# A change to a kernel

A Trainium2 kernel in raw Bass. Each change is traced through the code before it is run; then its result is given, and at the end why.

## The inputs

From the reference program:

~~~python
D_MODEL = 1024
BATCH = 1
SEQ = 256
DEPTH = 2
CTX_LEN = 256
GRID_W = 64
N_MOD = 9
D_FF = 2816
NORM_EPS = 1e-6
RWKV_HEAD = 64
D_RWKV = 3 * D_MODEL // 4
RWKV_HEADS = D_RWKV // RWKV_HEAD
DECAY_RANK = 64
ICLR_RANK = 64
GATE_RANK = 128
DECAY_SCALE = 0.606531
GN_EPS = 64e-5
D_FOURIER = D_MODEL // 4
FOURIER_GROUPS = 4
FOURIER_GROUP = D_FOURIER // FOURIER_GROUPS
D_A_IN = 3 * D_RWKV + DECAY_RANK + ICLR_RANK + GATE_RANK
D_EVEN_IN = D_A_IN + D_FOURIER
D_MIX_EVEN = D_RWKV + D_FOURIER
D_CONV = 3 * D_MODEL // 4
CONV_WIDTH = 31
POOL_WIDTHS = (2, 4, 8, 16)
D_POOL = D_MODEL // 4
POOL_GROUP = D_POOL // len(POOL_WIDTHS)
D_ODD_IN = 2 * D_CONV + D_POOL
D_MIX_ODD = D_CONV + D_POOL
DN_ALPHA = (2.0 * DEPTH) ** 0.25
DN_BETA = (8.0 * DEPTH) ** -0.25
LN_EPS = 1e-5
RG_WIDTH = D_MODEL
RG_BLOCKS = 16
RG_BLOCK = RG_WIDTH // RG_BLOCKS
CONV_W = 4
RG_C = 8.0
GLA_HEADS = 4
GLA_DK = (D_MODEL // 2) // GLA_HEADS
GLA_DV = D_MODEL // GLA_HEADS
GLA_RANK = 16
MLA_V = 128
def setup_inputs(seed=0):
    out = dict(first_inputs(seed))
    for name, value in second_inputs(seed + 1).items():
        if name != "x":
            out[name + "_2"] = value
    return out
def setup_inputs(seed=0):
    import zlib
    import numpy as np
    out = dict(_drawn_inputs(seed))
    spreads = {}
    factors = {'ctx': 3.627,
     'c_ctx': 5.616,
     'e_k_k': 6.907,
     'e_gn_w': 6.038,
     'e_gn_b': 8.0,
     'o_conv_b': 8.0,
     'o_cnorm_g': 4.989,
     'o_pool_scale': 3.985,
     'mod_b_2': 4.684,
     'conv_b_2': 8.0,
     'rg_ba_2': 31.733,
     'rg_bx_2': 8.0,
     'gla_wa2_2': 3.402,
     'gla_ba_2': 8.0,
     'gla_norm_g_2': 8.0,
     'q_norm_g_2': 8.0,
     'kv_norm_g_2': 8.0}
    for name, (base, spread) in spreads.items():
        noise = np.random.default_rng([zlib.crc32(name.encode()), seed]).standard_normal(out[name].shape)
        drawn = base * np.exp(spread * noise) if base else spread * noise
        out[name] = __import__('jax').numpy.asarray(drawn.astype(out[name].dtype))
    for name, factor in factors.items():
        out[name] = (out[name] * factor).astype(out[name].dtype)
    return out
~~~

## The kernel

This version passes the check below. Parts that the changes do not touch are left out, as marked.

~~~python
from contextlib import ExitStack
import numpy as np
import concourse.bass as bass
from concourse import mybir
ALU = mybir.AluOpType
ACT = mybir.ActivationFunctionType
AX = mybir.AxisListType
F32 = mybir.dt.float32
I32 = mybir.dt.int32
P = 128
D = 1024
DT = D // P
S = 256
# ... lines 14 to 23 left out
HD = 64
# ... lines 25 to 43 left out
def constant_table():
    parts, at, n = [], {}, 0
    def add(name, a):
        nonlocal n
        full = np.zeros((P, a.shape[1]), np.float32)
        full[:a.shape[0]] = a
        parts.append(full)
        at[name] = (n, a.shape[1])
        n += a.shape[1]
    add("ident", np.eye(P))
# ... lines 54 to 56 left out
    a = 2 * np.pi * np.outer(np.arange(HD), np.arange(HD)) / HD
    four_c = np.concatenate([np.kron(np.eye(2), np.cos(a)), np.kron(np.eye(2), np.sin(a))], 1) / np.sqrt(S * HD)
    b = 2 * np.pi * (np.outer(np.arange(S), np.arange(S)) % S) / S
    four_n = np.concatenate([np.cos(b)[:P], np.cos(b)[P:], -np.sin(b)[:P], -np.sin(b)[P:]], 1)
# ... lines 61 to 68 left out
    i = np.arange(HD)
# ... lines 70 to 72 left out
    for name, sign, pick in (("strict", 1.0, lambda u: u), ("incl", 1.0, lambda u: u | eye), ("nincl", -1.0, lambda u: u | eye),
                             ("nblk", -1.0, lambda u: u & blk), ("noff", -1.0, lambda u: u & ~blk),
                             ("mblk", -1.0, lambda u: u.T & blk)):
        both = np.concatenate([pick(u) for u in up], 1)
        add(name, np.concatenate([both, both], 0) * sign)
    add("eye64", np.concatenate([np.eye(HD)] * 2, 0))
    reset = np.ones((P, S))
    reset[:, ::HD] = 0.0
    add("reset", reset)
    h = HD // 2
    rot = np.zeros((HD, HD))
    rot[np.arange(h) + h, np.arange(h)] = -1.0
    rot[np.arange(h), np.arange(h) + h] = 1.0
    add("rot", rot)
# ... lines 87 to 94 stand in the diff
    add("eps", np.tile(np.array([[1e-6, 64e-5, 1e-5 / ALPHA ** 2, 1e-5, 1.0, 0.0, np.pi / 2]]), (P, 1)))
    at["resident"] = (0, n)
    add("four_n", four_n)
    add("four_c", four_c)
    add("pool", np.concatenate(pool, 1))
    return np.concatenate(parts, 1).astype(np.float32), at
class Events:
# ... lines 102 to 106 left out
    def after(self, chunk, name):
        return self.first[chunk] + self.names[chunk].index(name) + 1
class Chain:
    def __init__(self, eng, sem):
        self.eng, self.sem, self.n = eng, sem, 0
# ... lines 112 to 118 left out
def build(nc, t, out, table_at, stop=None):
    stop = STOP if stop is None else stop
    with ExitStack() as ctx:
        def sb(name, shape, dt=F32):
            return ctx.enter_context(nc.sbuf_tensor(name, shape, dt))
        def sem(name):
            return ctx.enter_context(nc.semaphore(name))
        ncols = table_at["resident"][1]
        CT = sb("CT", [P, ncols])
        VEC = sb("VEC", [P, VEC_ROWS])
        X = sb("X", [P, 2, DT, S])
        Y = sb("Y", [P, DT, 2 * S])
        ARENA = sb("ARENA", [P, AR])
        W = [sb(f"W{i}", [P, SLOT]) for i in range(2)]
        ADAW = sb("ADAW", [P, 2, GROUP, D])
        CB = sb("CB", [P, 2, D])
        JUNK = sb("JUNK", [P, D])
        SIL = sb("SIL", [P, 2, 2 * S])
        RS = sb("RS", [P, 2 * S])
        MOD = sb("MOD", [P, 5, NMOD * DT])
        GS = sb("GS", [P, 2, DT])
        HG = sb("HG", [P, 2, DT])
        SC = sb("SC", [P, 2, DT])
        PSF = ctx.enter_context(nc.psum_tensor("PS", [P, 8 * 512], F32))
        PS = [PSF[:, 512 * i:512 * (i + 1)] for i in range(8)]
# ... lines 144 to 153 left out
        PIECES = 4
        def tab(name):
            a, n = table_at[name]
            return CT[:, a:a + n]
# ... lines 158 to 160 left out
        ident, ones = tab("ident"), tab("ones")
        eps = {e: tab("eps")[:, k:k + 1] for k, e in enumerate(("rms", "gn", "ln", "rms2", "one", "zero", "halfpi"))}
# ... lines 163 to 173 left out
        s_mm = sem("dense_tile_done")
        s_ev = sem("dense_tile_read")
# ... lines 176 to 219 left out
        def wide(c, kt, cols=2 * P):
            return wslot(c)[:, 0:kt * cols].rearrange("p (k n) -> p k n", k=kt)
# ... lines 222 to 242 left out
        YO, FO = X[:, 1, 0:RT], X[:, 1, RT:DT]
        MU = sb("MU", [P, 2, 20])
        OKA = sb("OKA", [P, RT])
        WC = sb("WC", [P, 2, RT, 2])
# ... lines 247 to 267 left out
        def qs(t):
            return slice(TQ * t, TQ * (t + 1))
        def half(g):
            return slice(g * HD, (g + 1) * HD)
        def bank(t, s, g=0):
# ... lines 273 to 282 left out
        def flat(t, s, g=0):
            return bank(t, s, g)[:, 0:TQ * P]
        def part(buf, t):
# ... lines 286 to 329 left out
        FRONT = [([18, 6, 7], [8, 9, 10, 11, 12, 13], [14, 15, 16, 17]),
# ... lines 331 to 383 left out
        def proj_pe(pe, mm, sec, rhs):
            idx = sec["t0"]
            for j, (src, tiles) in enumerate(sec["chunks"]):
                c = sec["w0"] + j
                pe.wait_ge(s_w[c % 2], 32 * (c // 2 + 1))
                kt, n_ = src.shape[1], src.shape[2]
                for q in tiles:
# ... lines 391 to 393 left out
                    for k in range(kt):
                        last = mm(PS[idx % 4][0:m_, 0:S], wide(c, kt, n_)[:, k, q * P:q * P + m_], x(k),
                                  start=(k == 0), stop=(k == kt - 1))
                    last.then_inc(s_mm, 1)
                    idx += 1
        def rwkv_scan_pe(pe, mm, seq):
            lat = seq == 1
            def products(t, s, turn, *pairs):
                for q in range(TQ * t, TQ * (t + 1)):
                    o = slice((q % TQ) * HD, (q % TQ + 1) * HD)
                    for k, (left, right) in enumerate(pairs):
                        for f in range(2):
                            c = slice(q * P + f * HD, q * P + (f + 1) * HD)
                            for g in range(2):
                                x = left(g, f, q) if callable(left) else left[half(g), c]
                                y = right(g, f, q) if callable(right) else right[half(g), c]
                                to = bank(t, s, g)[half(f), o] if turn else bank(t, s, f)[half(g), o]
                                last = mm(to, x, y, start=(k == 0), stop=(k == len(pairs) - 1))
                return last
            def keys(n, which):
# ... lines 414 to 416 left out
            def beside(t, s, left, n):
                for q in range(TQ * t, TQ * (t + 1)):
                    for d in range(2):
                        for g in range(2):
                            c = q * P + d * HD
                            o = (q % TQ) * P
                            if lat:
                                last = mm(bank(t, s, d)[half(g), o:o + P], left[half(g), c:c + HD], kr4(n)[half(g), q, :, d],
                                          start=True, stop=True)
                            else:
                                last = mm(bank(t, s, d)[half(g), o:o + HD], left[half(g), c:c + HD],
                                          kr4(n)[half(g), q, 0, d], start=True, stop=True)
                return last
            def first_b(t, n):
                pe.wait_ge(s_po[t], e_pool.after(n, "KBH"))
                for q in range(TQ * t, TQ * (t + 1)):
                    for d in range(2):
                        for g in range(2):
                            c = q * P + d * HD
                            o = (q % TQ) * P + d * HD
                            last = mm(bank(t, 1)[half(g), o:o + HD], kr4(n)[half(g), q, 0, d], BH[half(g), c:c + HD],
# ... lines 438 to 442 left out
            def turned(t, s, g, src):
                for q in range(TQ * t, TQ * (t + 1)):
                    last = nc.tensor.transpose(bank(t, s, g)[:, (q % TQ) * P:(q % TQ + 1) * P], src[:, q * P:(q + 1) * P],
                                               ident)
                return last
# ... lines 448 to 453 left out
            for n in range(n0, n0 + CH):
# ... lines 455 to 488 left out
                for t in range(NT):
# ... lines 490 to 492 left out
                    turned(t, 1, 0, KH)
                    turned(t, 1, 1, BH).then_inc(s_pp[t], 1)
                for t in range(NT):
# ... lines 496 to 500 left out
                    turned(t, 1, 0, VC).then_inc(s_pp[t], 1)
# ... lines 502 to 504 left out
                for t in range(NT):
                    pe.wait_ge(s_vd[t], e_dve.after(n, "TI"))
                    pe.wait_ge(s_va[t], e_act.after(n, "VT"))
                    products(t, 0, True, (keys(n, 0), MST), (AK, VT0)).then_inc(s_pp[t], 1)
# ... lines 509 to 515 left out
                for t in range(NT):
# ... lines 517 to 520 left out
                    if lat:
                        pe.wait_ge(s_vd[t], e_dve.after(n, "UU0"))
                        products(t, 0, False, (MST, keys(n, 1)), (VT0, ARK), (UU0, ARB[n % 2])).then_inc(s_pp[t], 1)
        def spread(mm, banks, done):
            for g, b in enumerate(banks):
# ... lines 526 to 528 left out
                last.then_inc(done, 1)
        def rwkv_pe(pe, mm, ph):
            m = mixers["rwkv"]
            pe.wait_ge(s_y, ph[2])
            for seq in range(2):
# ... lines 534 to 536 left out
                order = first + middle + last
# ... lines 538 to 579 left out
            for g in range(3):
                mm(PS[g][:, :], tab("half"), YO[:, 2 * g:2 * g + 2, :], start=True, stop=True).then_inc(s_pm, 1)
            pe.wait_ge(s_post, 3)
            for g in range(3):
                mm(PS[3 + g][:, :], tab("half"), PT1[:, 2 * g:2 * g + 2, :], start=True, stop=True).then_inc(s_pm, 1)
# ... lines 585 to 616 left out
        def rwkv_scan_act(act, A, seq):
            def exps(t, n):
                for d in range(2):
                    c = n % CH if d == 0 else CH - 1 - n % CH
                    ex, inc = (0, 1) if d == 0 else (1, 0)
                    end = inc + (HD - 1 if d == 0 else 0)
                    a = c * (HD + 1)
                    qf = Q_[d][:, qs(t)].rearrange("p m c e -> p m (c e)")
                    A(kr4(n)[:, qs(t), 0, d], qf[:, :, a + ex:a + ex + HD], ACT.Exp)
                    if seq == 1:
                        A(kr4(n)[:, qs(t), 1, d], qf[:, :, a + inc:a + inc + HD], ACT.Exp)
                    ins = A(WC[:, n % 2, qs(t), d], qf[:, :, a + end], ACT.Exp)
                ins.then_inc(s_ex[t], 1)
# ... lines 630 to 643 left out
            for n in range(n0, n0 + CH):
# ... lines 645 to 663 left out
                for t in range(NT):
                    act.wait_ge(s_pp[t], e_pe.after(n, "KBT"))
                    A(part(KHT, t), flat(t, 1, 0), ACT.Copy)
                    A(part(BHT, t), flat(t, 1, 1), ACT.Copy, scale=-1.0).then_inc(s_va[t], 1)
# ... lines 668 to 687 left out
        def rwkv_act(act, A, link, ph):
# ... lines 689 to 692 left out
            for seq in range(2):
# ... lines 694 to 696 left out
                def tile(f):
# ... lines 698 to 700 left out
                    if f >= 20:
                        A(U_[:, f - 20], ps, ACT.Copy).then_inc(s_ev, 1)
# ... lines 703 to 706 left out
                    A(target(f), ps, ACT.Copy, scale=MU[:, 0, f:f + 1]).then_inc(s_ev, 1)
                def up(i):
# ... lines 709 to 713 left out
                    A(SG[:, i % 2], PS[idx % 4][:, 0:S], ACT.Sigmoid, bias=vec("e_w0", i)).then_inc(s_ev, 1)
                    act.wait_ge(s_mm, idx + 2)
                    A(KA[d][:, q], PS[(idx + 1) % 4][:, 0:S], ACT.Sigmoid, bias=vec("e_a0", i)).then_inc(s_ev, 1)
# ... lines 717 to 745 left out
            A(CN, PS[3][0:2 * RT, 0:S], ACT.Sqrt, bias=eps["gn"][0:2 * RT], scale=1.0 / HD).then_inc(s_pa, 1)
            for tt in range(2):
                act.wait_ge(s_pm, 11 + tt)
                A(F1[:, tt], PS[1 + tt][:, :].rearrange("p (a b) -> p a b", a=2), ACT.Copy).then_inc(s_pa, 1)
            act.wait_ge(s_pm, 16)
            A(FO, PS[1][:, :].rearrange("p (a b) -> p a b", a=2), ACT.Copy).then_inc(s_pa, 1)
# ... lines 752 to 848 left out
        def rwkv_keys_pool(pool, seq):
# ... lines 850 to 852 left out
            order = [f for of in FRONT[seq] for f in of if f < 20]
            for i in range(2 * RT):
                d, q = divmod(i, RT)
                pool.wait_ge(s_ev, at["up", i] + 2)
                pool.wait_ge(s_shift, before + order.index(6 + q) + 2)
# ... lines 858 to 862 left out
        def rwkv_scan_pool(pool, seq):
# ... lines 864 to 868 left out
            def keys(t, n):
# ... lines 870 to 915 left out
        def rwkv_dve(dve, V, link, ph):
# ... lines 917 to 927 left out
            for seq in range(2):
# ... lines 929 to 963 left out
                for i, f in enumerate(last):
                    tile(f)
                    if i == 0:
                        dve.wait_ge(s_nr, seq + 1)
                        link(V.tensor_scalar(CN, CN, 1e-12, None, ALU.max))
                        V.reciprocal(CN, CN).then_inc(s_cn, 1)
# ... lines 970 to 991 left out
            V.reciprocal(CN, CN).then_inc(s_cn, 1)
# ... lines 993 to 1055 left out
        def conv_phases(layer):
# ... lines 1057 to 1087 left out
            def act1(act, A, link):
                def diagonals(f):
                    if f >= 3:
                        act.wait_ge(s_cp, f - 2)
                    for k in range(PTAPS):
                        last = A(DIAG[:, f % 3, k], ident, ACT.Copy, scale=vec("o_conv_w", CT_ * (VTAPS + k) + f))
                    last.then_inc(s_dg, 1)
                act.wait_ge(s_ev, sec["t0"])
                for f in range(3):
                    diagonals(f)
                for i in range(14):
# ... lines 1099 to 1101 left out
                    if i >= 12:
                        ins = A(PQ[:, i - 12], ps, ACT.Copy)
                    elif i % 4 < 2:
                        ins = A(UP[:, f, PAD:PAD + S], ps, ACT.Copy)
# ... lines 1106 to 1109 left out
                for par in range(2):
                    q = QM.rearrange("p t (g two c) -> p t g two c", g=2, two=2)
                    ins = A(q[:, :, :, par], PS[6 + par][:, 0:S].rearrange("p (t g c) -> p t g c", t=2, g=2), ACT.Copy)
                ins.then_inc(s_cz, 1)
                diagonals(3)
                act.wait_ge(s_cq, 2)
                for g in range(2):
                    ins = A(ZC[:, 6 + g], PS[5][:, g * S:(g + 1) * S], ACT.Copy, scale=vec("o_pool_scale", g))
                ins.then_inc(s_cz, 1)
                for f in range(4, CT_):
                    diagonals(f)
# ... lines 1121 to 1146 left out
            for i in range(3):
                two = slice(2 * i, 2 * i + 2)
# ... lines 1149 to 1174 left out
            def dve2(dve, V, link):
                dve.wait_ge(s_rs, n_rs)
                link(V.reciprocal(RS[:, 0:S], RS[:, 0:S]))
# ... lines 1178 to 1193 left out
        VTOK = X[:, 1].rearrange("p a b -> p (a b)").rearrange("p (t n) -> p t n", t=2)
        AF = ADAW[:, :, :, :].rearrange("p a b c -> p (a b c)")
        def spare(first, *shape):
            a = AF[:, first:first + int(np.prod(shape))]
            names = "abcd"[:len(shape)]
            return a.rearrange(f"p ({' '.join(names)}) -> p {' '.join(names)}", **dict(zip(names, shape)))
        RGW = spare(0, 2, DT, HD)
        WA2 = spare(1024, 512)
        QD, KI, KE = spare(1536, 4, S), spare(2560, 4, S), spare(3584, 4, S)
        KET = spare(4608, 2, 512)
        ZA = spare(5632, S)
        BC, DX = spare(6144, 4, S), spare(7168, 4, S)
        SCO = spare(7168, 4, 4, HD)
        RR = region(12312, [4, S])
        SPL = sb("SPL", [P, 5, DT])
        DEC = sb("DEC", [P, 4, 4])
# ... lines 1210 to 1239 left out
        def gla_phases(layer):
# ... lines 1241 to 1245 left out
            def pe(pe, mm):
# ... lines 1247 to 1257 left out
                for f in range(DT):
                    for g in range(2):
                        pe.wait_ge(s_ev, idx - 3)
                        for b in range(2):
                            h = slice(b * HD, (b + 1) * HD)
# ... lines 1263 to 1281 left out
                for h in range(4):
                    for c in range(4):
                        tok = slice(c * HD, (c + 1) * HD)
# ... lines 1285 to 1289 left out
                for tt in range(2):
                    for h in range(4):
                        last = nc.tensor.transpose(PS[idx % 4][:, h * P:(h + 1) * P], KE[:, h, tt * P:(tt + 1) * P],
                                                   ident)
# ... lines 1294 to 1296 left out
                for h in range(4):
                    for par in range(2):
                        pe.wait_ge(s_ev, idx - 3)
                        r = slice(par * HD, (par + 1) * HD)
# ... lines 1301 to 1306 left out
                for h in range(4):
                    for q in range(2):
                        pe.wait_ge(s_ev, idx - 3)
                        v = slice(h * S + q * P, h * S + (q + 1) * P)
# ... lines 1311 to 1330 left out
            def act(act, A, link):
                act.wait_ge(s_xr, n_sp)
                A(SPL[:, 1], SPL[:, 0], ACT.Exp, scale=-1.0).then_inc(s_ga, 1)
                act.wait_ge(s_ga, e_done)
                A(SPL[:, 2], SPL[:, 1], ACT.Ln, bias=eps["one"]).then_inc(s_ga, 1)
                idx = m["p1"]["t0"]
                for i in range(17):
                    act.wait_ge(s_mm, idx + 1)
                    b = PS[idx % 4][:, 0:S]
                    if i < 8:
                        A(XAP[:, i, 3:S + 3], b, ACT.Copy).then_inc(s_ev, 1)
                    elif i == 8:
                        A(ZA[0:16], b[0:16], ACT.Copy).then_inc(s_ev, 1)
                    elif i < 13:
                        A(QG[:, i - 9], b, ACT.Copy, scale=P ** -0.5).then_inc(s_ev, 1)
                    else:
                        A(KG[:, i - 13], b, ACT.Copy).then_inc(s_ev, 1)
                    idx += 1
                for h in range(4):
                    act.wait_ge(s_mm, idx + 1)
                    A(LA[:, h], PS[idx % 4][:, 0:S], ACT.Identity, bias=vec("gla_ba_2", h)).then_inc(s_ev, 1)
                    idx += 1
                for f in range(DT):
                    for g, (dst, name) in enumerate(((AR_, "rg_ba_2"), (AI, "rg_bx_2"))):
                        act.wait_ge(s_mm, idx + 1)
                        A(dst[:, f], PS[idx % 4][:, 0:S], ACT.Sigmoid, bias=vec(name, f)).then_inc(s_ev, 1)
                        idx += 1
                for i in range(24):
                    act.wait_ge(s_mm, idx + 1)
                    b = PS[idx % 4][:, 0:S]
                    if i < 8:
                        j, tt = i // 2, i % 2
                        A(VTOK[:, tt, j * S:(j + 1) * S], b, ACT.Copy).then_inc(s_ev, 1)
# ... lines 1364 to 1368 left out
                    if i == 0:
# ... lines 1370 to 1372 left out
                        A(DX, DX, ACT.Exp, scale=-1.0).then_inc(s_ga, 1)
                        act.wait_ge(s_ga, 4)
                        A(DX, DX, ACT.Ln, bias=eps["one"]).then_inc(s_ga, 1)
                    elif i == 2:
# ... lines 1377 to 1379 left out
                        A(AR_, AR_, ACT.Exp).then_inc(s_ga, 1)
# ... lines 1381 to 1383 left out
                    elif i == 7:
                        act.wait_ge(s_xr, n_be)
                        A(QD, BC, ACT.Exp)
                        A(KI, BC, ACT.Exp, scale=-1.0)
                        A(KE, DX, ACT.Exp).then_inc(s_ga, 1)
                        bc = BC.rearrange("p h (c e) -> p h c e", c=4)
                        A(DEC[:, :, :], bc[:, :, :, HD - 1], ACT.Exp).then_inc(s_ga, 1)
# ... lines 1391 to 1393 left out
                for g in range(2):
                    act.wait_ge(s_mm, idx + 1)
                    A(RR[:, 2 * g:2 * g + 2], PS[idx % 4][:, :].rearrange("p (a b) -> p a b", a=2), ACT.Sqrt,
                      bias=eps["rms2"], scale=1.0 / S).then_inc(s_ev, 1)
                    idx += 1
            def dve(dve, V, link):
# ... lines 1400 to 1408 left out
                link(V.reciprocal(SPL[:, 3], SPL[:, 3]))
# ... lines 1410 to 1435 left out
                link(V.reciprocal(YH, YH))
                say(V.scalar_tensor_tensor(TH, TH, 2.0, YH, ALU.mult, ALU.mult), n_th)
                for h in range(4):
                    ins = V.tensor_tensor_scan(BC[:, h], tab("reset"), LA[:, h], 0.0, ALU.mult, ALU.add)
# ... lines 1440 to 1461 left out
                for par in range(2):
                    r = slice(par * HD, (par + 1) * HD)
                    for h in range(4):
                        ins = V.scalar_tensor_tensor(sv[r, h, :, par], pv[r, h], 3.0e38,
                                                     tab("incl")[r, 0:HD].unsqueeze(1).to_broadcast([HD, 2, HD]), ALU.min,
# ... lines 1467 to 1487 left out
                link(V.reciprocal(RR, RR))
# ... lines 1489 to 1498 left out
        NH = 8
        CQ = region(0, [3, S])
        QN = region(768, [NH, S])
        KN = region(2816, [NH, S])
        QP = region(4864, [NH, S])
        QR = region(6912, [NH, S])
        KP = region(8960, [S])
        KPR = region(9216, [S])
        COS, SIN = region(9472, [S]), region(9728, [S])
# ... lines 1508 to 1524 stand in the diff
            m = dict(p1=proj([(w[:, :, 0:256], [0, 1]), (w[:, :, 256:448], [0, 1])]))
            m["nrm"] = count["t"]
            count["t"] += 2
            m["up"] = proj([(t["w_q_up_2"][0].rearrange("(k p) n -> p k n", p=P), list(range(16))),
                            (t["w_kv_up_2"][0].rearrange("(k p) n -> p k n", p=P), list(range(12)))])
            m["rot"] = count["t"]
            m["att"] = m["rot"] + 5
            count["t"] = m["att"] + 3 * NH
            wo = t["odd_w_out_2"][0].rearrange("(k p) n -> p k n", p=P)
            m["pout"] = proj([(wo[:, :, 256 * j:256 * (j + 1)], [0, 1]) for j in range(4)])
            m["t1"] = count["t"]
            def first(sp):
                sp.dma_start(POSI[:, :], t["positions_2"][0:1, :].to_broadcast([HD, S])).then_inc(s_pos, 16)
            m["p1"]["first"] = first
            m["phases"] = mla_phases
            return m
        def mla_phases(layer):
# ... lines 1542 to 1547 stand in the diff
                idx = m["nrm"]
                pe.wait_ge(s_ma, 1)
                pe.wait_ge(s_ev, idx)
                for g, tiles in enumerate(((0, 1), (2,))):
                    for q in tiles:
                        last = mm(PS[idx % 4][:, 0:S], ones, SQM[:, q], start=(q == tiles[0]), stop=(q == tiles[-1]))
                    last.then_inc(s_mm, 1)
# ... lines 1555 to 1562 left out
                for part, (off, m_) in enumerate(((0, P), (P, HD))):
                    for h in range(NH):
# ... lines 1565 to 1572 left out
                wk = wide(c, 1, 2048)[:, 0].rearrange("p (h two n) -> p h two n", h=NH, two=2)
                for h in range(NH):
# ... lines 1575 to 1584 left out
                for g in range(4):
                    pe.wait_ge(s_ev, idx - 3)
                    mm(PS[idx % 4][0:HD, :], tab("rot")[0:HD], QP[0:HD, 2 * g:2 * g + 2], start=True, stop=True)\
                        .then_inc(s_mm, 1)
                    idx += 1
                pe.wait_ge(s_ev, idx - 3)
                mm(PS[idx % 4][0:HD, 0:S], tab("rot")[0:HD], KP[0:HD], start=True, stop=True).then_inc(s_mm, 1)
                idx += 1
# ... lines 1593 to 1627 stand in the diff
                idx = m["p1"]["t0"]
                for i in range(4):
                    act.wait_ge(s_mm, idx + 1)
                    if i < 3:
                        A(CQ[:, i], PS[idx % 4][:, 0:S], ACT.Copy).then_inc(s_ev, 1)
                    else:
                        A(KP[0:HD], PS[idx % 4][0:HD, 0:S], ACT.Copy).then_inc(s_ev, 1)
# ... lines 1635 to 1637 left out
                for g in range(2):
                    act.wait_ge(s_mm, idx + 1)
                    A(ANG[:, g], PS[idx % 4][:, 0:S], ACT.Sqrt, bias=eps["rms2"], scale=1.0 / (256, 128)[g])\
                        .then_inc(s_ev, 1)
                    idx += 1
                for i in range(16):
                    act.wait_ge(s_mm, idx + 1)
                    if i < 8:
                        A(QN[:, i], PS[idx % 4][:, 0:S], ACT.Copy, scale=192 ** -0.5).then_inc(s_ev, 1)
                    else:
                        A(QP[0:HD, i - 8], PS[idx % 4][0:HD, 0:S], ACT.Copy, scale=192 ** -0.5).then_inc(s_ev, 1)
                    idx += 1
                for i in range(12):
                    act.wait_ge(s_mm, idx + 1)
                    if i < 8:
                        A(KN[:, i], PS[idx % 4][:, 0:S], ACT.Copy).then_inc(s_ev, 1)
                    else:
                        i -= 8
                        A(VM[:, i // 2, (i % 2) * 512:(i % 2 + 1) * 512], PS[idx % 4][:, :], ACT.Copy)\
                            .then_inc(s_ev, 1)
                    idx += 1
# ... lines 1659 to 1671 stand in the diff
                    dve.wait_ge(s_xr, k)
                dve.wait_ge(s_pos, 16)
                h64 = slice(0, HD)
                link(V.tensor_copy(SIN[h64], POSI[:, :]))
                link(V.tensor_scalar(SIN[h64], SIN[h64], tab("freq")[h64], None, ALU.mult))
                link(V.tensor_scalar(COS[h64], SIN[h64], 1.0 / TWO_PI, 12582912.0, ALU.mult, ALU.add))
# ... lines 1678 to 1686 left out
                link(V.reciprocal(ANG[:, 0:2], ANG[:, 0:2]))
# ... lines 1688 to 1697 left out
                    idx += 1
                dve.wait_ge(s_mm, idx + 1)
                V.tensor_tensor(KPR[h64], PS[idx % 4][h64, 0:S], SIN[h64], ALU.mult).then_inc(s_ev, 1)
                idx += 1
                dve.wait_ge(s_ev, idx)
                link(V.tensor_tensor(QP[h64], QP[h64], COS[h64].unsqueeze(1).to_broadcast([HD, NH, S]), ALU.mult))
# ... lines 1704 to 1738 stand in the diff
        few = [1, 0, 1, 1, 0, 1, 0, 1, 1, 0, 1] + [1] * 4
        F = [ffn(f1[0], d1[0], 2 * S, [2, 1, 1, 2, 1, 1, 2, 1, 1, 1, 1] + [3, 2, 2, 2], 0, 2, 0.5)]
        mixers["rwkv"] = rwkv_plan()
        F += [ffn(f2[0], d2[0], S, [1, 1, 0, 1, 1, 0, 1, 1, 0, 1, 1] + [1] * 4, 0, 8, 0.5),
              ffn(f1[1], d1[1], S, few, 1, 2, 0.5)]
        mixers["conv"] = conv_plan()
# ... lines 1745 to 1759 left out
        def add(kind, *args):
            phases.append((kind, *args))
# ... lines 1762 to 1764 left out
        def sum_squares(T, scale, e, centred=False):
            seqs = T // S
            for i in range(PIECES):
                ks = slice(DT // PIECES * i, DT // PIECES * (i + 1))
                add("squares", [X[:, s, ks] for s in range(seqs)], [SQ[:, ks, s * S:(s + 1) * S] for s in range(seqs)],
# ... lines 1770 to 1835 left out
        def _(sp):
            sp.dma_start(X[:, :, :, :].rearrange("p s k n -> p (s k n)"), t["xT"]).then_inc(s_x, 16)
# ... lines 1838 to 1848 left out
            def load_down(sec, j, u):
                c = sec["w0"] + PAIRS + u
                for g in range(2):
                    ks = slice(g * PAIRS, (g + 1) * PAIRS)
                    sp.dma_start(wide(c, FT)[:, ks], sec["down"][:, ks, bass.ds(j * (2 * P), 2 * P)])\
                      .then_inc(s_w[c % 2], 16)
            for sec in plan:
# ... lines 1856 to 1871 left out
                else:
                    if "first" in sec:
                        sec["first"](sp)
                    for j, (src, tiles) in enumerate(sec["chunks"]):
                        c = sec["w0"] + j
                        free(c)
                        kt, n = src.shape[1], src.shape[2]
                        ns = slice(0, n)
                        halves = [(slice(0, kt // 2), ns), (slice(kt // 2, kt), ns)] if kt > 1 else \
                            [(slice(0, 1), slice(0, n // 2)), (slice(0, 1), slice(n // 2, n))]
                        for ks, cs in halves:
                            sp.dma_start(wide(c, kt, n)[:, ks, cs], src[:, ks, cs]).then_inc(s_w[c % 2], 16)
# ... lines 1884 to 1887 left out
            for i in range(PIECES):
                ks = slice(DT // PIECES * i, DT // PIECES * (i + 1))
                sp.wait_ge(s_xr, n_final - PIECES + 1 + i)
                sp.dma_start(out[:, ks.start * S:ks.stop * S], X[:, 0, ks].rearrange("p k n -> p (k n)")).then_inc(s_out, 16)
# ... lines 1892 to 1910 left out
        def _(pe):
# ... lines 1912 to 1924 left out
            def ffn(sec, n_y):
                T, w0, t0, per = sec["T"], sec["w0"], sec["t0"], sec["per"]
                def unit(u, dyn):
# ... lines 1928 to 1930 left out
                    for q in range(2):
                        for g in range(2):
                            idx = t0 + per * u + (2 * q + g if per == 4 else q)
                            bank = PS[idx % 4]
                            if per == 4 or g == 0:
                                wait_bank(idx, None if dyn is None else dyn * per)
                            o = bank[:, :] if per == 4 else bank[:, g * S:(g + 1) * S]
# ... lines 1938 to 1961 left out
            def total(T, src, kt, n_sq, n_rs):
                if n_rs:
                    pe.wait_ge(s_rs, n_rs)
                for k in range(kt):
                    if k % (kt // len(n_sq)) == 0:
                        pe.wait_ge(s_sq, n_sq[k // (kt // len(n_sq))])
                    last = mm(NORM_PS[:, 0:T], ones, src[:, k, 0:T], start=(k == 0), stop=(k == kt - 1))
# ... lines 1969 to 1974 left out
            for ph in phases:
# ... lines 1976 to 1983 left out
                elif ph[0] == "xsum":
                    pe.wait_ge(s_rs, ph[2])
                    for k in range(DT):
                        for q, v in ph[1][k]:
                            pe.wait_ge(q, v)
                        last = mm(NORM_PS[:, 0:S], ones, X[:, 0, k], start=(k == 0), stop=(k == DT - 1))
# ... lines 1990 to 1996 left out
        def _(act):
            A = nc.scalar.activation
            link = Chain(act, s_act)
            def ffn(sec):
                T, t0, per, k0 = sec["T"], sec["t0"], sec["per"], sec["silu0"]
                def gate(f, u, dyn):
# ... lines 2003 to 2009 left out
                    bank = idx if dyn is None else idx + per
                    A(SIL[:, u % 2, 0:T], PS[bank % 4][:, 0:T], ACT.Silu).then_inc(s_silu, 1)
# ... lines 2012 to 2016 left out
            def squares(src, dst, n_wait, kt=DT):
# ... lines 2018 to 2022 left out
            def root(T, scale, e, n, n_y, n_x):
# ... lines 2024 to 2028 left out
                A(RS[:, 0:T], NORM_PS[:, 0:T], ACT.Sqrt, bias=eps[e], scale=scale).then_inc(s_rs, 1)
# ... lines 2030 to 2058 left out
        def _(dve):
            V = nc.vector
            link = Chain(dve, s_dve)
            def ada(g):
                layer, tile = ADA_GROUPS[g]
                dve.wait_ge(s_adaw[g % 2], 16 * (g // 2 + 1))
                for i in range(GROUP):
                    w = ADAW[:, g % 2, i]
                    if layer == 0:
# ... lines 2068 to 2070 left out
                        V.scalar_tensor_tensor(JUNK[:, :], w, 1.0, CB[:, 1], ALU.mult, ALU.mult,
                                               accum_out=MOD[:, 4, tile + i:tile + i + 1]).then_inc(s_junk, 1)
                    ins = V.scalar_tensor_tensor(w, w, 1.0, CB[:, 1 if layer > 1 else 0], ALU.mult, ALU.mult,
                                                 accum_out=MOD[:, layer, tile + i:tile + i + 1])
                ins.then_inc(s_acc, 1)
                if g + 1 in LAYER_GROUPS:
                    dve.wait_ge(s_acc, g + 1)
                    a = PRE_TILES if layer == 0 else 0
                    for m in (0, 4) if layer == 0 else (layer,):
                        link(V.tensor_tensor(MOD[:, m, a:MT], MOD[:, m, a:MT], bias(layer)[:, a:MT], ALU.add))
            def bias(layer):
                return vec("ada_b", MT * layer, MT) if layer < 2 else vec("mod_b_2", MT * (layer - 2), MT)
            def first_mods():
                per = PRE_TILES // PRE
                for c in range(PRE):
# ... lines 2086 to 2088 left out
                    V.tensor_tensor(MOD[:, 4, a:a + per], pv[:, 1], bias(0)[:, a:a + per], ALU.add)
                    V.tensor_tensor(MOD[:, 0, a:a + per], pv[:, 0], bias(0)[:, a:a + per], ALU.add).then_inc(s_ev, 1)
# ... lines 2091 to 2098 left out
            def ffn(sec):
                T, t0, per, k0 = sec["T"], sec["t0"], sec["per"], sec["silu0"]
                done = [sec["group0"]]
                def rows(slot):
                    for _ in range(slot):
                        ada(done[0])
                        done[0] += 1
# ... lines 2106 to 2123 left out
                for u in range(4):
                    rows(sec["groups"][PAIRS + u])
                    for q in range(2):
# ... lines 2127 to 2129 left out
                        for s in range(T // S):
                            ins = V.scalar_tensor_tensor(X[:, s, n], PS[idx % 4][:, s * S:(s + 1) * S], HG[:, s, n:n + 1],
                                                         X[:, s, n], ALU.mult, ALU.add)
                        ins.then_inc(s_ev, 1)
                dve.wait_ge(s_ev, sec["t1"])
            def rms(layer, k, T, n_rs, g, n_y):
                seqs = T // S
                first = n_y == PIECES
                kt = DT // PIECES
# ... lines 2139 to 2142 left out
                def normed(i):
                    for s in range(seqs):
                        link(V.tensor_tensor(Y[:, i:i + kt, s * S:(s + 1) * S], X[:, s, i:i + kt],
                                             RS[:, s * S:(s + 1) * S].unsqueeze(1).to_broadcast([P, kt, S]),
                                             ALU.mult))
                def modulated(i):
                    for s, m in ((0, layer), (1, 4))[:seqs]:
                        for j in range(i, i + kt):
# ... lines 2151 to 2157 left out
                link(V.reciprocal(RS[:, 0:T], RS[:, 0:T]))
                if first:
                    for i in range(0, DT, kt):
# ... lines 2161 to 2188 left out
            def center(n_ns, n_x):
                dve.wait_ge(s_ns, n_ns)
                link(V.tensor_scalar(RS[:, 0:S], NORM_PS[:, 0:S], 1.0 / D, None, ALU.mult))
                kt = DT // PIECES
# ... lines 2193 to 2197 left out
            def layer_norm(n_rs, at, n_x, then, n_y):
# ... lines 2199 to 2202 left out
                kt = DT // PIECES
# ... lines 2204 to 2251 left out
    both = np.stack([np.asarray(inputs[name]).reshape(S, DT, P) for name in ("x", "ctx")])
# ... lines 2253 to 2267 left out
~~~

## The check

Each version is built for the chip and then run in the instruction-level simulator with its race detector on. The run must end, and the outputs must be finite and agree with the reference within bounds. A version can fail by a data race, a semaphore race, a deadlock, NaN or inf, wrong values, a read of memory that it has not written, or a refusal by the build. The simulator fills memory that was never written with NaN and refuses most reads of bytes that still belong to an earlier tile.

## Change 1, to the kernel above

~~~diff
--- before.py
+++ after.py
@@ -87,8 +87,7 @@
     f = (np.float32(10000.0) ** (-np.arange(h, dtype=np.float32) / np.float32(h))).astype(np.float32)
     add("freq", np.concatenate([f, f])[:, None])
     q = np.arange(P)
-    add("causal", np.concatenate([(np.arange(S)[None] > q[:, None]) * -3.0e38,
-                                  (np.arange(S)[None] > q[:, None] + P) * -3.0e38], 1))
+    add("causal", (np.arange(P)[None] > q[:, None]) * -1.0e30)
     head = (np.arange(RT * P) // HD)[:, None] == np.arange(2 * RT)[None, :]
     add("heads", head.reshape(RT, P, 2 * RT).transpose(1, 0, 2).reshape(P, RT * 2 * RT))
     add("spread", head.T)
@@ -1508,17 +1507,18 @@
         ANG = region(9984, [3, S])
         VM = region(10752, [2, NH * P])
         ZM = region(12800, [NH, S])
-        SCR = spare(512, 2, 2, S)
-        PEX = spare(1536, 2, 2, S)
-        PTR = spare(2560, 2, 2, S)
+        SEEN = [slice(0, P), slice(P, P + S)]
+        PEX = spare(512, 3, P + S)
+        SDIAG = spare(1664, 2, 2, P)
+        PTR = spare(2176, 2, P + S)
         SQM = spare(3584, 3, S)
-        MXS = sb("MXS", [P, 2, 6])
+        MXS = sb("MXS", [P, 3, 6])
         POSI = sb("POSI", [HD, S], I32)
         s_pos = sem("positions_loaded")
         s_ma = sem("mla_scalar_step")
         s_mp = sem("softmax_max_ready")
         s_me = sem("softmax_exp_ready")
-        s_mn = sem("softmax_scaled")
+        s_mn = sem("softmax_diagonals_ready")
         s_mt = sem("probabilities_copied")
         def mla_plan():
             w = t["odd_w_in_2"][0].rearrange("(k p) n -> p k n", p=P)
@@ -1542,6 +1542,12 @@
             m = mixers["mla"]
             n_y = n["y"]
             n_ang, n_lat, n_rope = [bump("x") for _ in range(3)]
+            order = ["s0", "s1"]
+            for h in range(NH):
+                order += [f"s{h + 2}"] * (h + 2 < NH) + [f"t{h}"] + [f"v{h - 1}"] * (h > 0)
+            order += [f"v{NH - 1}"]
+            def done(what, h):
+                return m["att"] + order.index(f"{what}{h}") + 1
             def pe(pe, mm):
                 pe.wait_ge(s_y, n_y)
                 proj_pe(pe, mm, m["p1"], lambda i: lambda k: Y[:, k, 0:S])
@@ -1593,35 +1599,42 @@
                 pe.wait_ge(s_xr, n_rope)
                 pe.wait_ge(s_ev, idx)
                 def scores(h):
-                    o = idx0 + 3 * h
-                    bank = PS[h % 2]
+                    if h >= 3:
+                        pe.wait_ge(s_me, 2 * (h - 2))
+                    bank = PS[h % 3]
                     for qt in range(2):
                         q = slice(qt * P, (qt + 1) * P)
-                        mm(bank[:, qt * S:(qt + 1) * S], QN[:, h, q], KN[:, h], start=True, stop=False)
-                        last = mm(bank[:, qt * S:(qt + 1) * S], QP[0:HD, h, q], KP[0:HD], start=False, stop=True)
+                        keys = slice(0, (qt + 1) * P)
+                        mm(bank[:, SEEN[qt]], QN[:, h, q], KN[:, h, keys], start=True, stop=False)
+                        mm(bank[:, SEEN[qt]], QP[0:HD, h, q], KP[0:HD, keys], start=False, stop=False)
+                        last = mm(bank[:, 2 * qt * P:(2 * qt + 1) * P], ident, tab("causal"), start=False, stop=True)
                     last.then_inc(s_mm, 1)
-                idx0 = idx
+                def turned(h):
+                    pe.wait_ge(s_mn, h + 1)
+                    if h >= 2:
+                        pe.wait_ge(s_mt, h - 1)
+                    bank = PS[3 + h % 2]
+                    for part in range(3):
+                        o = slice(part * P, (part + 1) * P)
+                        last = mm(bank[:, o], PEX[:, h % 3, o], SDIAG[:, h % 2, min(part, 1)], start=True, stop=True)
+                    last.then_inc(s_mm, 1)
                 def values(h):
-                    pe.wait_ge(s_mn, h + 1)
-                    for kt in range(2):
-                        for qt in range(2):
-                            last = nc.tensor.transpose(PS[2][:, kt * S + qt * P:kt * S + (qt + 1) * P],
-                                                       PEX[:, h % 2, qt, kt * P:(kt + 1) * P], ident)
-                    last.then_inc(s_mm, 1)
                     pe.wait_ge(s_mt, h + 1)
-                    for kt in range(2):
-                        last = mm(PS[3][:, 0:S], VM[:, kt, h * P:(h + 1) * P], PTR[:, h % 2, kt], start=(kt == 0),
-                                  stop=(kt == 1))
-                    last.then_inc(s_mm, 1)
+                    if h >= 2:
+                        pe.wait_ge(s_ev, m["att"] + 3 * (h - 1))
+                    bank = PS[6 + h % 2]
+                    mm(bank[:, 0:S], VM[:, 0, h * P:(h + 1) * P], PTR[:, h % 2, 0:S], start=True, stop=False)
+                    mm(bank[:, P:S], VM[:, 1, h * P:(h + 1) * P], PTR[:, h % 2, S:S + P], start=False, stop=True)\
+                        .then_inc(s_mm, 1)
                 scores(0)
+                scores(1)
                 for h in range(NH):
-                    if h + 1 < NH:
-                        if h >= 1:
-                            pe.wait_ge(s_mp, 2 * h)
-                        scores(h + 1)
+                    if h + 2 < NH:
+                        scores(h + 2)
+                    turned(h)
                     if h:
-                        pe.wait_ge(s_ev, idx0 + 3 * h)
-                    values(h)
+                        values(h - 1)
+                values(NH - 1)
                 pe.wait_ge(s_ev, m["pout"]["t0"])
                 proj_pe(pe, mm, m["pout"], lambda i: lambda k: ZM[:, k])
             def act(act, A, link):
@@ -1659,13 +1672,23 @@
                 act.wait_ge(s_xr, n_ang)
                 A(COS[0:HD], COS[0:HD], ACT.Sin)
                 A(SIN[0:HD], SIN[0:HD], ACT.Sin).then_inc(s_ma, 1)
+                def exps(h):
+                    act.wait_ge(s_mp, h + 1)
+                    if h >= 3:
+                        act.wait_ge(s_mm, done("t", h - 3))
+                    for qt in range(2):
+                        A(PEX[:, h % 3, SEEN[qt]], PS[h % 3][:, SEEN[qt]], ACT.Exp, bias=MXS[:, h % 3, qt:qt + 1],
+                          accum_out=MXS[:, h % 3, 2 + qt:3 + qt]).then_inc(s_me, 1)
+                exps(0)
+                exps(1)
                 for h in range(NH):
-                    for qt in range(2):
-                        act.wait_ge(s_mp, 2 * h + qt + 1)
-                        if h >= 2:
-                            act.wait_ge(s_ev, m["att"] + 3 * (h - 1))
-                        A(PEX[:, h % 2, qt], SCR[:, h % 2, qt], ACT.Exp, bias=MXS[:, h % 2, qt:qt + 1],
-                          accum_out=MXS[:, h % 2, 2 + qt:3 + qt]).then_inc(s_me, 1)
+                    if h + 2 < NH:
+                        exps(h + 2)
+                    if h:
+                        act.wait_ge(s_mm, done("v", h - 1))
+                        A(ZM[:, h - 1], PS[6 + (h - 1) % 2][:, 0:S], ACT.Copy).then_inc(s_ev, 3)
+                act.wait_ge(s_mm, done("v", NH - 1))
+                A(ZM[:, NH - 1], PS[6 + (NH - 1) % 2][:, 0:S], ACT.Copy).then_inc(s_ev, 3)
             def dve(dve, V, link):
                 def say(ins, k):
                     ins.then_inc(s_xr, 1)
@@ -1704,35 +1727,34 @@
                 link(V.tensor_tensor(QP[h64], QP[h64], QR[h64], ALU.add))
                 link(V.tensor_tensor(KP[h64], KP[h64], COS[h64], ALU.mult))
                 say(V.tensor_tensor(KP[h64], KP[h64], KPR[h64], ALU.add), n_rope)
-                def soft(h):
-                    dve.wait_ge(s_mm, idx + (1 if h == 0 else 3 * h - 1))
+                def maxima(h):
+                    dve.wait_ge(s_mm, done("s", h))
+                    if h >= 3:
+                        dve.wait_ge(s_mn, h - 2)
                     for qt in range(2):
-                        if h >= 2:
-                            dve.wait_ge(s_me, 2 * (h - 2) + qt + 1)
-                        link(V.tensor_tensor(SCR[:, h % 2, qt], PS[h % 2][:, qt * S:(qt + 1) * S], tab("causal")[:, qt * S:(qt + 1) * S], ALU.add))
-                        V.tensor_reduce(MXS[:, h % 2, qt:qt + 1], SCR[:, h % 2, qt], AX.X, ALU.max, negate=True)\
-                            .then_inc(s_mp, 1)
-                        dve.wait_ge(s_mp, 2 * h + qt + 1)
-                def rest(h):
+                        ins = V.tensor_reduce(MXS[:, h % 3, qt:qt + 1], PS[h % 3][:, SEEN[qt]], AX.X, ALU.max,
+                                              negate=True)
+                    ins.then_inc(s_mp, 1)
+                def diagonals(h):
                     dve.wait_ge(s_me, 2 * h + 2)
-                    link(V.reciprocal(MXS[:, h % 2, 4:6], MXS[:, h % 2, 2:4]))
+                    link(V.reciprocal(MXS[:, h % 3, 4:6], MXS[:, h % 3, 2:4]))
+                    if h >= 2:
+                        dve.wait_ge(s_mm, done("t", h - 2))
                     for qt in range(2):
-                        ins = V.tensor_scalar(PEX[:, h % 2, qt], PEX[:, h % 2, qt], MXS[:, h % 2, 4 + qt:5 + qt], None,
-                                              ALU.mult)
+                        ins = V.tensor_scalar(SDIAG[:, h % 2, qt], ident, MXS[:, h % 3, 4 + qt:5 + qt], None, ALU.mult)
                     ins.then_inc(s_mn, 1)
-                def out_(h):
-                    seen = idx + 1 + 3 * h + (1 if h + 1 < NH else 0)
-                    dve.wait_ge(s_mm, seen + 1)
-                    V.tensor_copy(PTR[:, h % 2], PS[2][:, :].rearrange("p (a b) -> p a b", a=2)).then_inc(s_mt, 1)
-                    dve.wait_ge(s_mm, seen + 2)
-                    V.tensor_copy(ZM[:, h], PS[3][:, 0:S]).then_inc(s_ev, 3)
-                    dve.wait_ge(s_ev, idx + 3 * (h + 1))
-                soft(0)
+                def copied(h):
+                    dve.wait_ge(s_mm, done("t", h))
+                    if h >= 2:
+                        dve.wait_ge(s_mm, done("v", h - 2))
+                    V.tensor_copy(PTR[:, h % 2], PS[3 + h % 2][:, 0:P + S]).then_inc(s_mt, 1)
+                maxima(0)
+                maxima(1)
                 for h in range(NH):
-                    rest(h)
-                    if h + 1 < NH:
-                        soft(h + 1)
-                    out_(h)
+                    diagonals(h)
+                    if h + 2 < NH:
+                        maxima(h + 2)
+                    copied(h)
                 proj_add(dve, V, m["pout"])
             add("do", pe, act, dve)
         mixers = {}
~~~

### Trace

1. Hunks in order.
   - Table: "causal" shrinks from 512 columns to 128, at -1e30.
   - Buffers: `SCR` goes; `PEX`, `SDIAG`, `PTR` take new places in `ADAW`; `MXS` becomes [P,3,6]; `s_mn` gets a new meaning.
   - `order` and `done` give `s_mm` values.
   - PE: scores in PS[0..2], `turned` in PS[3..4], `values` in PS[6..7].
   - ACT: `exps` reads PSUM directly and ACT now copies `ZM` and increments `s_ev` by 3.
   - DVE: `maxima`, `diagonals`, `copied`.

2. Space. `PEX = spare(512, 3, P + S)` covers 512 to 1664. `SDIAG` covers 1664 to 2176 and `PTR` 2176 to 2944. `SQM` starts at 3584. None overlap, and all lie inside the former span 512 to 3584. `MXS` grows by 24 bytes per partition while the resident table loses 1536. Later table columns move, but `tab` looks them up by name.

3. Does the mask land correctly? For qt=0 the keys are 0:128 into columns 0:128. For qt=1 they are 0:256 into 128:384. The third matmul writes `2*qt*P:(2*qt+1)*P`, so 0:128 and 256:384. The latter holds keys 128..255 for queries 128..255. `ident.T @ causal` gives row q, column k, -1e30 where k>q, which is the diagonal block both times. Keys 128..255 for the first queries are not computed, nor used by anything in step 4. Zero times -1e30 stays finite, and each row keeps its own key, so the maximum is an ordinary score.

4. Does the transposed product match? `mm(bank[:, o], PEX[:, h % 3, o], SDIAG[..., min(part, 1)])` yields [key, query] = PEX[query, key] * r[query]. Part 0 is keys 0 with queries 0; part 1 is keys 0 with queries 1; part 2 is keys 1 with queries 1. `values` takes `PTR[..., 0:S]` with `VM[:, 0]` into 0:256, then `PTR[..., S:S+P]` with `VM[:, 1]` added into 128:256. That is the causal sum exactly.

5. Written bits. In scores, the qt=1 `start=True` clears the bits of the whole bank by the Trainium skill's PSUM page, but the qt=0 group is already finished and its data stays. The mask matmul then finds bits set at 256:384 and adds. In `values` the second matmul adds where bits are set. Columns 128:256 of scores and 0:128 of values never see `stop=True`. Is that harmful? The same page says `last_mm` has no observable effect and permits a synchronised read of a partial sum. Whether groups are checked more strictly is not shown.

6. `s_mm` numbering. `order` is s0, s1, s2, t0, s3, t1, v0, s4, t2, v1, ..., s7, t5, v4, t6, v5, t7, v6, v7. That is 24 entries, equal to `3 * NH`. PE issues `scores(0)`, `scores(1)`, then per h `scores(h+2)`, `turned(h)`, `values(h-1)`, last `values(7)`, with one increment each. The sequences agree: done("t",0)=att+4, done("v",0)=att+7, done("v",7)=att+24.

7. Score bank reuse. `scores(3)` waits `s_me >= 2`, both exps of head 0, which followed `maxima(0)` through `s_mp >= 1`. `scores(7)` waits 10, heads 0..4, and bank 1 was last head 4. Banks 0..2 are first free by `pe.wait_ge(s_ev, idx)`. Within a head, DVE reads first and ACT after `s_mp`, so there is no collision.

8. `PEX` and `MXS`. `exps(3)` waits done("t",0), freeing slot 0 of `PEX`. Its `accum_out` overwrites MXS columns 2:4, which `diagonals(0)` read: `maxima(3)` waits `s_mn >= 1`, then raises `s_mp` to 4, on which ACT waits. `maxima(3)` overwrites columns 0:2, whose reader `exps(0)` finished before `scores(3)`, which done("s",3) follows. For head 7 the values are s_mn 5, s_mp 8, done("t",4), all of head 4. Only the second reduction increments `s_mp`; the VectorE queue is strict FIFO with a pipeline drain between operations, and this increment rides on the later one.

9. `SDIAG`, `PTR`, banks 3 and 4. `diagonals(2)` waits t0. `turned(2)` waits `s_mn >= 3` and `s_mt >= 1`, so `copied(0)` has released PS[3]. `copied(2)` waits t2 and v0, so PTR slot 0 is free. The reciprocal is followed by a `link` before its result becomes a scalar operand.

10. Banks 6 and 7. `values(2)` waits `s_ev >= att + 3`, the copy of ZM 0; `values(7)` waits att+18, six copies, the last of which is head 5 in the same bank 7. Could another engine's increments meet these waits? All DVE evictions before attention reached att before `scores(0)`, and DVE's next ones follow pout matmuls that wait for att+24. Only ACT increments `s_ev` in between.

11. Prior users of banks 4, 6, 7 include conv. Their readers precede `Y`, on which PE waited by `s_y`. After attention, PE passes `s_ev >= m["pout"]["t0"]`, met only after ZM 7, itself after v7 and `s_mt = 8`. So pout writes and the reads of `ZM` are ordered.

12. Deadlock. Loop 0: s2 is unblocked, diag0 needs exps0, max2 needs s2, exps2 needs max2, t0 needs diag0, copied0 needs t0. Loop 1: s3 needs exps0, max3 needs s3, exps3 needs max3 and t0, t1 needs diag1, v0 needs copied0, ZM0 needs v0. Loop 3: s5 needs exps2, t3 needs diag3 and copied1, v2 needs copied2 and ZM0, and ACT put ZM0 behind exps3 only. Tail: t7 needs diag7, copied7 needs t7 and v5, v7 needs copied7 and ZM5. Every need points to work issued earlier.

13. Removed waits. The old DVE wait on `s_ev` after each ZM copy went together with that copy, and no later DVE line shown reads `ZM`. Operands are legal: DVE and ACT read PSUM with one PSUM input, PE writes fp32 up to 256 columns within a bank.

14. Weighing. No fault was found. The riskiest new access is ACT's sum written into the three-slot `MXS` over a value DVE may still read, closed by `dve.wait_ge(s_mn, h - 2)` ahead of `s_mp`. The remainder of doubt is the partly stopped accumulation groups. The forecast is that the version passes.

Verdict before the run: it passes the check (chance of passing: 85 in 100).

### Result

The version passed the check.

## Why change 1 passed

A near version failed with a data race:

~~~text
PsumBankConflict: PSUM bank conflict (core 0): Activation READ(PS) and the earlier DVE READ(PS) both use PSUM bank 0, partitions 0-31, and nothing orders them: the earlier instruction is DVE instruction #1611 and engine Activation is only synchronized with DVE instructions through #1610.
Prior Instruction I-15471 : DVE TensorReduce out=[dt.float32@MXS_set+1:[[18, 128], [1, 1]]] in=[dt.float32@PS_set+128:[[4096, 128], [1, 256]]] op=AluOpType.max axis=AxisListType.X negate=True  update:S[softmax_max_ready]++1
[cut]
~~~

From that version to this one:

~~~diff
--- before.py
+++ after.py
@@ -1674,8 +1674,8 @@
                 A(SIN[0:HD], SIN[0:HD], ACT.Sin).then_inc(s_ma, 1)
                 def exps(h):
+                    act.wait_ge(s_mp, h + 1)
+                    if h >= 3:
+                        act.wait_ge(s_mm, done("t", h - 3))
                     for qt in range(2):
-                        act.wait_ge(s_mp, 2 * h + qt + 1)
-                        if h >= 3 and qt == 0:
-                            act.wait_ge(s_mm, done("t", h - 3))
                         A(PEX[:, h % 3, SEEN[qt]], PS[h % 3][:, SEEN[qt]], ACT.Exp, bias=MXS[:, h % 3, qt:qt + 1],
                           accum_out=MXS[:, h % 3, 2 + qt:3 + qt]).then_inc(s_me, 1)
@@ -1733,6 +1733,7 @@
                         dve.wait_ge(s_mn, h - 2)
                     for qt in range(2):
-                        V.tensor_reduce(MXS[:, h % 3, qt:qt + 1], PS[h % 3][:, SEEN[qt]], AX.X, ALU.max, negate=True)\
-                            .then_inc(s_mp, 1)
+                        ins = V.tensor_reduce(MXS[:, h % 3, qt:qt + 1], PS[h % 3][:, SEEN[qt]], AX.X, ALU.max,
+                                              negate=True)
+                    ins.then_inc(s_mp, 1)
                 def diagonals(h):
                     dve.wait_ge(s_me, 2 * h + 2)
~~~

The change makes ACT read the score bank directly with `ACT.Exp`, while DVE reads the same bank for its maxima. Head h uses one bank, `PS[h % 3]`, for both query tiles. The two reductions and two exponentials touch different columns in part, but that does not separate them.

The near version incremented `s_mp` on each reduction, and ACT waited for `2 * h + qt + 1`. The first exponential could therefore start after the first reduction, while DVE was still reading columns 128 to 383. The message names that second reduction (`PS_set+128`, 256 elements, DVE #1611) and says Activation was synchronized only through #1610.

Here only the later reduction carries `ins.then_inc(s_mp, 1)`, and both exponentials follow `act.wait_ge(s_mp, h + 1)`. The Trainium skill's PSUM page states that VectorE's queue is strict FIFO and that an engine-attached update fires on completion, so the count covers both reads.

The deciding rule is in the message and on that page: two engines may not use one bank and quadrant at once, two reads included. The page reports error 1004 and wrong read data for ScalarE against VectorE on trn2; the near version on a chip is not run. In the other direction, `pe.wait_ge(s_me, 2 * (h - 2))` holds back the bank's next scores, and with them the next maxima, until both exponentials end.

The trace in hindsight. The forecast was right. Steps 7 and 8 decided it: "DVE reads first and ACT after `s_mp`", and "Only the second reduction increments `s_mp`".

Step 8 has one false phrase: for head 7, "s_mn 5, s_mp 8, done("t",4), all of head 4". `s_mp` 8 comes from head 7's own `maxima(7)`; the other two are of head 4.

The step 5 doubt about groups without a covering `stop=True` is settled for the build and simulator only. Step 11's account of earlier readers of banks 4, 6 and 7 rested on left-out lines.

Step 14 ranked the `MXS` reuse as riskiest, whereas the near version broke on two reads of one score bank.

To carry over. When an intermediate SBUF copy is dropped so that ScalarE and VectorE both read one PSUM bank, check that the semaphore releasing the second engine covers the first engine's last access to the whole bank, not only its access to matching columns.
